# A change to a kernel

A Trainium2 kernel in Tile. Each change is traced through the code before it is run; then its result is given, and at the end why.

## The inputs

From the reference program:

~~~python
D_MODEL = 1024
BATCH = 1
SEQ = 512
DEPTH = 2
N_MIXERS = 2
EXPAND = 2
D_INNER = EXPAND * D_MODEL
M_HEADS = 4
M_HEAD_DIM = D_INNER // M_HEADS
CONV_WIDTH = 4
G_HEADS = 4
G_KEY_DIM = D_INNER // 2
G_KEY_HEAD = G_KEY_DIM // G_HEADS
G_VAL_HEAD = D_INNER // G_HEADS
G_GATE_RANK = 16
G_GATE_TAU = 16.0
G_IN_WIDTH = 2 * G_KEY_DIM + 2 * D_INNER + G_GATE_RANK
CHUNK = 64
NORM_EPS = 1e-6
N_MLSTM_LAYERS = (DEPTH + 1) // 2
N_GLA_LAYERS = DEPTH // 2
kernel_name = 'hybrid_mlstm_gla_sandwich'
_drawn_inputs = setup_inputs
def setup_inputs(seed: int = 0) -> dict:
    key = jax.random.key(seed)
    ks = jax.random.split(key, 24)
    nA, nB, E, D = N_MLSTM_LAYERS, N_GLA_LAYERS, D_INNER, D_MODEL
    def nrm(k, shape, scale=1.0):
        return jax.random.normal(k, shape, jnp.float32) * scale
    f_bias = jnp.linspace(3.0, 6.0, M_HEADS, dtype=jnp.float32)[None, :] + nrm(ks[10], (nA, M_HEADS), 0.1)
    i_bias = nrm(ks[11], (nA, M_HEADS), 0.1)
    return {
        'x': nrm(ks[0], (BATCH, SEQ, D)),
        'pre_norm_w': 1.0 + nrm(ks[1], (DEPTH, D), 0.02),
        'post_norm_w': 1.0 + nrm(ks[2], (DEPTH, D), 0.02),
        'm_w_in': nrm(ks[3], (nA, D, 2 * E), D ** -0.5),
        'm_conv_w': nrm(ks[4], (nA, CONV_WIDTH, E), CONV_WIDTH ** -0.5),
        'm_conv_b': nrm(ks[5], (nA, E), 0.02),
        'm_wq': nrm(ks[6], (nA, M_HEADS, M_HEAD_DIM, M_HEAD_DIM), M_HEAD_DIM ** -0.5),
        'm_wk': nrm(ks[7], (nA, M_HEADS, M_HEAD_DIM, M_HEAD_DIM), M_HEAD_DIM ** -0.5),
        'm_wv': nrm(ks[8], (nA, M_HEADS, M_HEAD_DIM, M_HEAD_DIM), M_HEAD_DIM ** -0.5),
        'm_w_gate': nrm(ks[9], (nA, 3 * E, 2 * M_HEADS), 0.1 * (3 * E) ** -0.5),
        'm_b_gate': jnp.concatenate([i_bias, f_bias], axis=-1),
        'm_norm_w': 1.0 + nrm(ks[12], (nA, E), 0.02),
        'm_skip': 1.0 + nrm(ks[13], (nA, E), 0.02),
        'm_w_out': nrm(ks[14], (nA, E, D), E ** -0.5),
        'g_w_in': nrm(ks[15], (nB, D, G_IN_WIDTH), D ** -0.5),
        'g_w_gate_up': nrm(ks[16], (nB, G_GATE_RANK, G_KEY_DIM), G_GATE_RANK ** -0.5),
        'g_b_gate': nrm(ks[17], (nB, G_KEY_DIM), 0.1),
        'g_norm_w': 1.0 + nrm(ks[18], (nB, E), 0.02),
        'g_w_out': nrm(ks[19], (nB, E, D), E ** -0.5),
    }
def setup_inputs(seed=0):
    import zlib
    import numpy as np
    out = dict(_drawn_inputs(seed))
    spreads = {}
    factors = {}
    for name, (base, spread) in spreads.items():
        noise = np.random.default_rng([zlib.crc32(name.encode()), seed]).standard_normal(out[name].shape)
        drawn = base * np.exp(spread * noise) if base else spread * noise
        out[name] = __import__('jax').numpy.asarray(drawn.astype(out[name].dtype))
    for name, factor in factors.items():
        out[name] = (out[name] * factor).astype(out[name].dtype)
    return out
~~~

## The kernel

This version passes the check below. Parts that the changes do not touch are left out, as marked.

~~~python
from contextlib import ExitStack
import numpy as np
import concourse.bass as bass
import concourse.tile as tile
from concourse import mybir
from concourse._compat import with_exitstack
F32 = mybir.dt.float32
F32R = mybir.dt.float32r
I32 = mybir.dt.int32
AF = mybir.ActivationFunctionType
ALU = mybir.AluOpType
AX = mybir.AxisListType
P = 128
T = 512
D = 1024
E = 2048
KD = D // P
KE = E // P
NH = 4
HT = 4
EPS = 1e-6
NEG = -1.0e30
OFF = [0, 512, 896, 1152]
WID = [512, 384, 256, 128]
SW = 1280
PV_PRE = 0
PV_POST = 16
PV_CW = 32
PV_CB = 96
PV_MNW = 112
PV_SKIP = 128
PV_GB = 144
PV_GNW = 152
PV_BI = 168
PV_BF = 169
NPV = 170
MAX_HALF = 32.0
NT2 = 63
LA = 2
def exact_scores(nc, A, G, qraw, kraw, sq, masks, tmps, pss, mm, lvl_masks):
    for i in range(2):
        nc.sync.dma_start(masks[i], lvl_masks[i])
    e, sc = tmps
    for h in range(NH):
        nc.vector.memset(A[h], 0.0)
        for lv, half in enumerate([256, 128, 64, 32, 16, 8, 4, 2, 1, 0]):
            for i in range(2):
# ... lines 48 to 53 left out
                nc.vector.tensor_sub(e.rearrange("p (b t) -> p b t", t=2 * half), gb,
                                     gb[:, :, half - 1:half].broadcast_to(list(gb.shape)))
                nc.scalar.activation(e, e, AF.Abs)
                nc.scalar.activation(e, e, AF.Exp, scale=-1.0 / 16)
                nc.vector.tensor_mul(sq[i], q, e)
                nc.vector.tensor_mul(sq[2 + i], k, e)
            if half >= P:
                for sb in range(4):
# ... lines 62 to 64 left out
                    t0 = s0 - s0 % (2 * half) + half
                    ps = pss[sb % 2]
                    for i in range(2):
                        mm(ps[:, 0:half], sq[2 + i][:, s0:s0 + P], sq[i][:, t0:t0 + half], i == 0, i == 1)
# ... lines 69 to 71 left out
            m = masks[(lv - 2) // 4][:, (lv - 2) % 4 * P:((lv - 2) % 4 + 1) * P]
            for sb in range(4):
                ps = pss[sb % 2]
                sl = slice(sb * P, (sb + 1) * P)
                for i in range(2):
                    mm(ps[:, 0:P], sq[2 + i][:, sl], sq[i][:, sl], i == 0, i == 1)
                nc.scalar.mul(sc[:, sl], ps[:, 0:P], 1.0 / 16)
                nc.vector.copy_predicated(A[h][:, OFF[sb]:OFF[sb] + P], m, sc[:, sl])
@with_exitstack
def tile_mlstm_gla(ctx, tc, xT, pvec, cst, wg, wvT, w_min, w_qk, w_v, w_mout,
                   w_gqk, w_gr, w_gu, w_gv, w_gz, w_gout, lvl_masks, outT):
    nc = tc.nc
    cp = ctx.enter_context(tc.tile_pool(name="cp", bufs=1))
    wp = ctx.enter_context(tc.tile_pool(name="wp", bufs=3))
    tp = ctx.enter_context(tc.tile_pool(name="tp", bufs=1))
    dp = ctx.enter_context(tc.tile_pool(name="dp", bufs=1, space=bass.MemoryType.DRAM))
    pp = ctx.enter_context(tc.tile_pool(name="pp", bufs=1, space=bass.MemoryType.PSUM))
    ctx.enter_context(tc.manual_schedule(engines={mybir.EngineType.PE, mybir.EngineType.Activation,
                                                  mybir.EngineType.DVE}))
    def t2(name, dt=F32):
        return tp.tile([P, T], dt, tag="t2", bufs=NT2, name=name)
    def t2s(name, n, dt=F32):
        return [t2(f"{name}{i}", dt) for i in range(n)]
    def t5(name, dt=F32):
        return tp.tile([P, SW], dt, tag="t5", bufs=7, name=name)
    def psum(name):
        return pp.tile([P, T], F32, tag="ps", bufs=8, name=name)
    def mm(out, lhsT, rhs, start, stop):
        nc.tensor.matmul(out, lhsT=lhsT, rhs=rhs, start=start, stop=stop)
    HALF = [slice(0, T // 2), slice(T // 2, T)]
    FULL = slice(0, T)
    table = [None]
    def use(name):
        if table[0] != name:
            nc.scalar.preload_act_table_set(name)
            table[0] = name
    LNEXP, SILU = "natural_log_exp_and_others", "silu_and_others"
    def split(hi, lo, src):
        nc.scalar.copy(hi, src)
        nc.vector.tensor_sub(lo, src, hi.bitcast(F32))
    jobs, laters, steps = [], [], []
    def job(fn, *srcs, n=1):
        jobs.append((fn, srcs, n))
    def later(k, fn):
        laters.append([k, fn])
    def load_raw(src):
        raw = wp.tile([P, 1024], F32, tag="raw", name="raw")
        nc.sync.dma_start(raw, src)
        return raw
    def split_chunk(raw, kind):
        if kind == "ring":
            hi = wp.tile([P, 1024], F32R, tag="whi", name="whi")
            lo = wp.tile([P, 1024], F32R, tag="wlo", name="wlo")
        elif kind == "keep":
            hi, lo = t5("khi", F32R)[:, 0:1024], t5("klo", F32R)[:, 0:1024]
        else:
            hi, lo = t2s("khi", 2, F32R), t2s("klo", 2, F32R)
            for i in range(2):
                split(hi[i], lo[i], raw[:, i * T:(i + 1) * T])
            return hi, lo
        split(hi, lo, raw)
        return [hi[:, 0:T], hi[:, T:]], [lo[:, 0:T], lo[:, T:]]
    def part(w, off, n):
        return w[off // T][:, off % T:off % T + n]
    def run_jobs():
        srcs = [x for _, ss, _ in jobs for x in ss]
        raws, ready, used = [], [], 0
        for fn, ss, n in jobs:
            used += len(ss)
            while len(ready) < min(used + LA, len(srcs)):
                while len(raws) < min(len(ready) + 3, len(srcs)):
                    raws.append(load_raw(srcs[len(raws)][0]))
                i = len(ready)
                ready.append(split_chunk(raws[i], srcs[i][1]))
            due = [x for x in laters if x[0] <= 1]
            for x in laters:
# ... lines 148 to 151 left out
            for _ in range(n):
                if steps:
                    steps.pop(0)()
            fn(*ready[used - len(ss):used])
        assert not steps and not laters
        jobs.clear()
    ring = lambda ap: (ap, "ring")
    keep = lambda ap: (ap, "keep")
    use(SILU)
    xt = t2s("x", KD)
    pv = cp.tile([P, NPV], F32, name="pv")
    nc.sync.dma_start(xt[0], xT[0:P])
    nc.sync.dma_start(pv, pvec)
    def col(i, rows=P):
        return pv[0:rows, i:i + 1]
    raw0 = []
    for k in range(1, KD):
        nc.sync.dma_start(xt[k], xT[k * P:(k + 1) * P])
        if k in (1, 5):
            raw0.append(load_raw(w_min[len(raw0)]))
    cs = cp.tile([P, 4 * P + 20], F32, name="cs")
    nc.scalar.dma_start(cs, cst)
    ident = cs[:, 0:P]
    ones_f = cs[:, P:2 * P]
    selg = cs[:, 3 * P:4 * P]
    csr = cp.tile([P, 3 * P + 20], F32R, name="csr")
    ident_r = csr[:, 0:P]
    ones_r = csr[:, P:2 * P]
    mneg_r = csr[:, 2 * P:3 * P]
    sel_r = csr[:, 3 * P:3 * P + 20]
    epst = cp.tile([P, 1], F32, name="epst")
    nc.vector.memset(epst, EPS)
    tiny = cp.tile([P, 1], F32, name="tiny")
    nc.vector.memset(tiny, 1e-37)
    def rstd_of(acc, n, sl=FULL):
        ps = psum("ssq")[:, sl]
        mm(ps, ones_f, acc[:, sl], True, True)
        rs = t2("rs")
        use(LNEXP)
        nc.scalar.activation(rs[:, sl], ps, AF.Ln, bias=epst, scale=1.0 / n)
        nc.scalar.activation(rs[:, sl], rs[:, sl], AF.Exp, scale=-0.5)
        return rs
    def add_square(acc, src, sl=FULL):
        sq = t2("sq")
        nc.scalar.square(sq[:, sl], src)
        if acc is None:
            return sq
        nc.vector.tensor_add(acc[:, sl], acc[:, sl], sq[:, sl])
        return acc
    def proj(ps, chunk, rhi, rlo, start=True, stop=True, sl=FULL):
        whi, wlo = chunk
        n = len(rhi)
        for k in range(n):
            wh, wl = part(whi, k * P, P), part(wlo, k * P, P)
            mm(ps, wh, rhi[k][:, sl], start and k == 0, False)
            mm(ps, wh, rlo[k][:, sl], False, False)
            mm(ps, wl, rhi[k][:, sl], False, stop and k == n - 1)
    def natural(pss, chunk, base, lhi, llo, total):
        whi, wlo = chunk
        for kk in range(2):
            k = base + kk
            wh, wl = whi[kk], wlo[kk]
            for st in range(4):
                tb = slice(st * P, (st + 1) * P)
                mm(pss[st], lhi[k][:, tb], wh, k == 0, False)
                mm(pss[st], lhi[k][:, tb], wl, False, False)
                mm(pss[st], llo[k][:, tb], wh, False, k == total - 1)
    ghi, glo = t2s("ghi", KD, F32R), t2s("glo", KD, F32R)
    first = []
    fps = [psum(f"u0{i}") for i in range(2)]
    def first_mm(i, k):
        (whi, wlo), ps = first[i], fps[i]
        wh, wl = part(whi, k * P, P), part(wlo, k * P, P)
        mm(ps, wh, ghi[k], k == 0, False)
        mm(ps, wh, glo[k], False, False)
        mm(ps, wl, ghi[k], False, k == KD - 1)
    accx = None
    for k in range(KD):
        nc.scalar.activation(ghi[k], xt[k], AF.Identity, scale=col(PV_PRE + k))
        nc.vector.scalar_tensor_tensor(glo[k], xt[k], col(PV_PRE + k), ghi[k].bitcast(F32),
                                       op0=ALU.mult, op1=ALU.subtract)
        if k in (1, 5):
            first.append(split_chunk(raw0[len(first)], "ring"))
        if k >= 1:
            for kk in ([0, 1] if k == 1 else [k]):
                first_mm(0, kk)
        if k >= 5:
            for kk in (range(6) if k == 5 else [k]):
                first_mm(1, kk)
    for k in range(KD):
        accx = add_square(accx, xt[k])
    nc.vector.tensor_copy(csr[:, 0:3 * P], cs[:, 0:3 * P])
    nc.vector.tensor_copy(csr[:, 3 * P:], cs[:, 4 * P:])
    wgs = t2("wgs")[:, 0:384].rearrange("p (a b) -> p a b", b=8)
    wgr = t2("wgr", F32R).rearrange("p (a b) -> p a b", b=16)
    wur = t2("wur", F32R)[:, 0:256].rearrange("p (a b) -> p a b", b=16)
    nc.scalar.dma_start(wgs, wg)
    hhi, hlo = t2s("hhi", KD, F32R), t2s("hlo", KD, F32R)
    uc_d = dp.tile([KE, P, T], F32, name="uc_d")
    gacc = psum("gacc")
    gcount = [0]
    def gate_add(w, hi, lo):
        for r in (hi, lo):
            mm(gacc[0:16, :], w, r, gcount[0] == 0, gcount[0] == 95)
            gcount[0] += 1
    A = [None] * NH
    V = [None] * NH
    st = {}
    uh, ul, ch, cl, q, kq = ({} for _ in range(6))
    def u_evac(n, src):
        uh[n], ul[n] = t2("uhi", F32R), t2("ulo", F32R)
        split(uh[n], ul[n], src)
        c = t2("conv")
        nc.scalar.activation(c, src, AF.Identity, bias=col(PV_CB + n), scale=col(PV_CW + 48 + n))
        for j in range(1, 4):
            nc.vector.scalar_tensor_tensor(c[:, j:], src[:, 0:T - j], col(PV_CW + 16 * (3 - j) + n),
                                           c[:, j:], op0=ALU.mult, op1=ALU.add)
        def act():
            uc = t2("uc")
            use(SILU)
            nc.scalar.activation(uc, c, AF.Silu)
            nc.sync.dma_start(uc_d[n], uc)
            ch[n], cl[n] = t2("chi", F32R), t2("clo", F32R)
            split(ch[n], cl[n], uc)
        later(1, act)
    def u_scaled(n, ps):
        u = t2("u32")
        nc.vector.tensor_mul(u, ps, st["rsx"])
        u_evac(n, u)
    def h_step(k):
        hf = t2("hf")
        nc.vector.scalar_tensor_tensor(hf, xt[k], col(PV_PRE + k), st["rsx"], op0=ALU.mult, op1=ALU.mult)
        split(hhi[k], hlo[k], hf)
    def u_job(n):
        def run(chunk):
            ps = psum("u")
            if n < 4:
                proj(ps, chunk, ghi, glo)
                if n == 2:
                    st["rsx"] = rstd_of(accx, D)
                    for i in range(2):
                        u_scaled(i, fps[i])
                u_scaled(n, ps)
                if n == 3:
                    steps.extend([lambda k=k: h_step(k) for k in range(KD)])
            else:
                proj(ps, chunk, hhi, hlo)
                u_evac(n, ps)
        job(run, ring(w_min[n]))
    def load_fold(h):
        st["wvt", h] = t2s("wvt", 4)
        for et in range(4):
            nc.sync.dma_start(st["wvt", h][et], wvT[h, et])
    def fold(h):
        ps = psum("gf")[:, 0:32].rearrange("p (a b) -> p a b", b=8)
        wt = st["wvt", h]
        for kt in range(4):
            for et in range(4):
                mm(ps[:, kt, :], wt[et][:, kt * P:(kt + 1) * P], wgs[:, 32 + 4 * h + et, :], et == 0, et == 3)
        o = wur[:, 4 * h:4 * h + 4, :]
        nc.scalar.copy(o[:, :, 0:8], ps)
        nc.vector.tensor_sub(o[:, :, 8:16], ps, o[:, :, 0:8].bitcast(F32))
        if h == 0:
            nc.scalar.copy(wgr[:, :, 0:8], wgs[:, 0:32, :])
            nc.vector.tensor_sub(wgr[:, :, 8:16], wgs[:, 0:32, :], wgr[:, :, 0:8].bitcast(F32))
    def v_evac(h, pss):
        V[h] = t2s(f"V{h}", 4)
        for i in range(4):
            vs = tp.tile([P, 1], F32, tag="vs", bufs=4, name="vs")
            vr = t2("vr")
            nc.scalar.activation(vr, pss[i], AF.Copy, accum_out=vs)
            vm = tp.tile([P, 1], F32, tag="vm", bufs=4, name="vm")
            nc.vector.tensor_scalar_mul(vm, vs, -1.0 / T)
            nc.vector.tensor_scalar_add(V[h][i], vr, vm)
    def v_job(h, c):
        def run(chunk):
            if c == 0:
                st["v"] = [psum("v") for _ in range(4)]
            pss = st["v"]
            natural(pss, chunk, 2 * c, [uh[4 * h + i] for i in range(4)], [ul[4 * h + i] for i in range(4)], 4)
            if c == 1:
                for i in range(4):
                    gate_add(wur[:, 4 * h + i, :], uh[4 * h + i], ul[4 * h + i])
                later(2 if h else 1, lambda: v_evac(h, pss))
        job(run, ring(w_v[2 * h + c]))
    def qk_job(h, which, c):
        d = (q, kq)[which]
        def run(chunk):
            whi, wlo = chunk
            for e in range(2):
                n = 4 * h + 2 * c + e
                ps = psum("qk")
                for k in range(4):
                    wh, wl = part(whi, k * 256 + e * P, P), part(wlo, k * 256 + e * P, P)
                    mm(ps, wh, ch[4 * h + k], k == 0, False)
                    mm(ps, wh, cl[4 * h + k], False, False)
                    mm(ps, wl, ch[4 * h + k], False, k == 3)
                d[n] = t2("qkh", F32R), t2("qkl", F32R)
                split(*d[n], ps)
            def gates():
                for e in range(2):
                    n = 4 * h + 2 * c + e
                    gate_add(wgr[:, 16 * which + n, :], *d[n])
            later(2, gates)
        job(run, ring(w_qk[which, 2 * h + c]))
    def score(h):
        A[h] = t5(f"A{h}")
        for sb in range(4):
            ps = psum("sc")
            ts = slice(sb * P, T)
            sl = slice(sb * P, (sb + 1) * P)
            o = ps[:, 0:WID[sb]]
            for i in range(4):
                n = 4 * h + i
                mm(o, kq[n][0][:, sl], q[n][0][:, ts], i == 0, False)
                mm(o, kq[n][0][:, sl], q[n][1][:, ts], False, False)
                mm(o, kq[n][1][:, sl], q[n][0][:, ts], False, i == 3)
            nc.scalar.mul(A[h][:, OFF[sb]:OFF[sb] + WID[sb]], o, float(T) ** -0.5)
    zs = [None] * KE
    znext = [0]
    raw_z = []
    def z_job(n=1):
        i = znext[0]
        znext[0] += 1
        def run(chunk):
            ps = psum("z")
            proj(ps, chunk, hhi, hlo)
            def evac():
                zs[i] = t2(f"z{i}")
                nc.scalar.copy(zs[i], ps)
                raw_z.append(i)
            later(1, evac)
        job(run, ring(w_min[16 + i]), n=n)
    def silu_z():
        use(SILU)
        for i in raw_z:
            nc.scalar.activation(zs[i], zs[i], AF.Silu)
        raw_z.clear()
    load_fold(0)
    for h in range(NH):
        if h:
            job(lambda h=h: load_fold(h), n=0)
        for i in range(4):
            if 4 * h + i >= 2:
                u_job(4 * h + i)
        job(lambda h=h: fold(h))
        for c in range(2):
            v_job(h, c)
        if h:
            job(lambda h=h: score(h - 1))
        for which in range(2):
            for c in range(2):
                qk_job(h, which, c)
    R16 = 16
    br = tp.tile([P, T], F32R, tag="br", name="br")
    ac = cp.tile([P, 4 * R16], F32, name="ac")
    g = {}
    def rows(name):
        g[name] = t2(name)[0:R16, :]
        return g[name]
    def gates1():
        nc.vector.memset(br.bitcast(F32), 0.0)
        nc.vector.memset(rows("zr"), 0.0)
        nc.scalar.copy(rows("gs"), gacc[0:16, :])
    def gates2():
        ips, fps = psum("ips"), psum("fps")
        mm(fps[0:R16, :], selg[0:16, 16:32], g["gs"], True, True)
        mm(ips[0:R16, :], selg[0:16, 0:16], g["gs"], True, True)
        gi, ab, lf = rows("gi"), rows("ab"), rows("lf")
        nc.scalar.activation(ab, fps[0:R16, :], AF.Abs, bias=col(PV_BF, R16))
        nc.vector.tensor_scalar(lf, fps[0:R16, :], scalar1=col(PV_BF, R16), scalar2=0.0,
                                op0=ALU.add, op1=ALU.min)
        use(LNEXP)
        nc.scalar.activation(ab, ab, AF.Exp, scale=-1.0)
        nc.scalar.activation(ab, ab, AF.Ln, bias=1.0)
        nc.scalar.activation(gi, ips[0:R16, :], AF.Identity, bias=col(PV_BI, R16))
        nc.vector.tensor_sub(lf, lf, ab)
        mrow, fm, gl, ar, bb = (rows(n) for n in ("mrow", "fm", "gl", "ar", "bb"))
        nc.vector.tensor_tensor(fm.rearrange("p (b t) -> p b t", t=P), lf.rearrange("p (b t) -> p b t", t=P),
                                selg[0:R16, 32:36].unsqueeze(2).broadcast_to([R16, 4, P]), op=ALU.mult)
        nc.vector.tensor_tensor_scan(gl, fm, g["zr"], 0.0, op0=ALU.add, op1=ALU.add)
        nc.vector.tensor_sub(ar, gi, gl)
        nc.vector.tensor_tensor_scan(mrow, lf, gi, 0.0, op0=ALU.add, op1=ALU.max)
        nc.vector.tensor_sub(bb, gl, mrow)
        nc.vector.tensor_scalar_max(mrow, mrow, -51.0)
    def gates3():
        nc.scalar.copy(br[0:16, :], g["bb"])
        nc.scalar.copy(br[64:80, :], g["mrow"])
        nc.vector.tensor_sub(br[32:48, :], g["bb"], br[0:16, :].bitcast(F32))
        nc.vector.tensor_sub(br[96:112, :], g["mrow"], br[64:80, :].bitcast(F32))
        aps = psum("aps")
        for sb in range(4):
            nc.tensor.transpose(aps[:, sb * R16:(sb + 1) * R16], g["ar"][:, sb * P:(sb + 1) * P],
                                ident[0:R16, 0:R16])
        nc.vector.tensor_copy(ac, aps[:, 0:4 * R16])
    yhi, ylo = [None] * KE, [None] * KE
    S, VS, EM = {}, {}, {}
    def split_scores(h):
        S[h] = t5("shi", F32R), t5("slo", F32R)
        split(*S[h], A[h])
    W = {}
    def decay(h):
        use(LNEXP)
        W[h] = t5("w")
        for sb in range(4):
            ps = psum("dm")
            j = 4 * h + sb
            n = WID[sb]
            mm(ps[:, 0:n], sel_r[0:112, j:j + 1].broadcast_to([112, P]), br[0:112, sb * P:T], True, False)
            mm(ps[:, 0:P], ident_r, mneg_r, False, True)
            nc.scalar.activation(W[h][:, OFF[sb]:OFF[sb] + n], ps[:, 0:n], AF.Exp,
                                 bias=ac[:, sb * R16 + j:sb * R16 + j + 1])
        mps = psum("mps")
        mm(mps, sel_r[0:112, 16 + h:17 + h].broadcast_to([112, P]), br[0:112, :], True, True)
        EM[h] = t2("em")
        nc.scalar.activation(EM[h], mps, AF.Exp, scale=-1.0)
    def weigh(h):
        nc.vector.tensor_mul(A[h], A[h], W[h])
    def split_v(h):
        VS[h] = t2s("vhi", 4, F32R), t2s("vlo", 4, F32R)
        for i in range(4):
            split(VS[h][0][i], VS[h][1][i], V[h][i])
    def attend(ps, h, vt):
        vs = slice(vt * P, (vt + 1) * P)
        (shi, slo), (vhi, vlo) = S[h], VS[h]
        for sb in range(4):
            o = ps[:, sb * P:T]
            sl = slice(OFF[sb], OFF[sb] + WID[sb])
            mm(o, vhi[sb][:, vs], shi[:, sl], sb == 0, False)
            mm(o, vhi[sb][:, vs], slo[:, sl], False, False)
            mm(o, vlo[sb][:, vs], shi[:, sl], False, sb == 3)
    HC, ACC, E2 = {}, {}, {}
    def m_num(h):
        den = psum("den")
        shi, slo = S[h]
        for sb in range(4):
            sl = slice(OFF[sb], OFF[sb] + WID[sb])
            mm(den[:, sb * P:T], ones_r, shi[:, sl], sb == 0, False)
            mm(den[:, sb * P:T], ones_r, slo[:, sl], False, sb == 3)
        ad = t2("ad")
        nc.scalar.activation(ad, den, AF.Abs)
        nc.vector.tensor_max(ad, ad, EM[h])
        E2[h] = t2("e2")
        nc.scalar.activation(E2[h], ad, AF.Square, scale=EPS ** 0.5)
        HC[h] = t2s("hc", 4)
        sqs = []
        for vt in range(4):
            n = 4 * h + vt
            ps = psum("num")
            attend(ps, h, vt)
            sqs.append(t2("sq"))
            nc.scalar.square(sqs[vt], ps)
            nc.vector.scalar_tensor_tensor(HC[h][vt], ps, col(PV_MNW + n), zs[n], op0=ALU.mult, op1=ALU.mult)
# ... lines 505 to 507 left out
    def load_uc(n):
        st["uc", n] = t2("ucr")
        nc.sync.dma_start(st["uc", n], uc_d[n])
    def m_skip(h, vt):
        n = 4 * h + vt
        if vt < 2:
            load_uc(n + 2)
        nc.vector.scalar_tensor_tensor(zs[n], st["uc", n], col(PV_SKIP + n), zs[n], op0=ALU.mult, op1=ALU.mult)
    def m_rstd(h):
        ps = psum("ssq")
        mm(ps, ones_f, ACC[h], True, True)
        rs = t2("rs")
        use(LNEXP)
        nc.vector.scalar_tensor_tensor(rs, ps, 1.0 / T, E2[h], op0=ALU.mult, op1=ALU.add)
        nc.scalar.activation(rs, rs, AF.Ln, bias=tiny)
        nc.scalar.activation(rs, rs, AF.Exp, scale=-0.5)
        st["rs", h] = rs
    def g_rstd(h):
        st["rs", h] = rstd_of(ACC[h], T)
    def m_y(h, vts):
        for vt in vts:
            nc.vector.tensor_mul(HC[h][vt], HC[h][vt], st["rs", h])
        for vt in vts:
            nc.vector.tensor_add(HC[h][vt], HC[h][vt], zs[4 * h + vt])
    def y_split(h, vts):
        for vt in vts:
            n = 4 * h + vt
            yhi[n], ylo[n] = t2(f"yhi{n}", F32R), t2(f"ylo{n}", F32R)
            split(yhi[n], ylo[n], HC[h][vt])
    z_job()
    job(lambda: (score(NH - 1), gates1()))
    job(gates2)
    z_job()
    z_job()
    job(gates3)
    z_job()
    job(lambda: (decay(0), weigh(0), split_scores(0), split_v(0)))
    z_job()
    job(lambda: (decay(1), weigh(1), split_scores(1), load_uc(0), load_uc(1)))
    z_job()
    z_job()
    def head_steps(h):
        m_rstd(h)
        if h + 2 < NH:
            decay(h + 2)
            steps.extend([lambda: (weigh(h + 2), split_scores(h + 2)), lambda: None])
        if h + 1 < NH:
            split_v(h + 1)
        m_y(h, (0, 1))
        steps.extend([lambda: (m_y(h, (2, 3)), y_split(h, (0, 1))), lambda: y_split(h, (2, 3))])
    for h in range(NH - 1):
        job(silu_z, n=0)
        job(lambda h=h: (m_num(h), [m_skip(h, vt) for vt in range(4)]))
        z_job()
        job(lambda h=h: head_steps(h))
        z_job()
        z_job()
        job(lambda h=h: [load_uc(4 * h + 4 + i) for i in range(2)], n=0)
    job(silu_z, n=0)
    job(lambda: (m_num(NH - 1), [m_skip(NH - 1, vt) for vt in range(4)]))
    OUT = {}
    NF = 3
    def out_full(src, n):
        def run(chunk):
            for half in range(2):
                OUT["ps", n, half] = psum("op")[:, HALF[half]]
                proj(OUT["ps", n, half], chunk, yhi[0:8], ylo[0:8], True, False, HALF[half])
        job(run, ring(src[2 * n]))
    def out_job(src, n, c, half, after=None):
        sl = HALF[half]
        def run(chunk):
            r = slice(8 * c, 8 * c + 8)
            if c == 0:
                OUT["ps", n, half] = psum("op")[:, sl]
            ps = OUT["ps", n, half]
            assert c == 0 or all(yhi[r])
            proj(ps, chunk, yhi[r], ylo[r], c == 0, c == 1, sl)
            if c == 1:
                if n == 0 and half == 0:
                    OUT["o"] = t2s("o", KD)
                nc.scalar.copy(OUT["o"][n][:, sl], ps)
                OUT["acc", half] = add_square(OUT["acc", half] if n else None, ps, sl)
            if after:
                after()
        job(run, ring(src[2 * n + c]))
    def residual(layer, half, src, done):
        sl = HALF[half]
        xr = {}
        def load(k):
            if k < KD:
                xr[k] = t2("xr")[:, sl]
                nc.sync.dma_start(xr[k], src(k)[:, sl])
        def rstd():
            OUT["rs", half] = rstd_of(OUT["acc", half], D, sl)
            load(0)
            load(1)
        def add(k):
            o = OUT["o"][k][:, sl]
            nc.vector.scalar_tensor_tensor(o, o, col(PV_POST + 8 * layer + k), OUT["rs", half][:, sl],
                                           op0=ALU.mult, op1=ALU.mult)
            if k:
                done(k - 1, OUT["o"][k - 1][:, sl], sl)
            nc.vector.tensor_add(o, o, xr[k])
            load(k + 2)
            if k == KD - 1:
                done(k, o, sl)
        return rstd, add
    def out_stage(src, early, after_half):
        out_full(src, 0)
        job(early)
        for n in range(1, NF):
            out_full(src, n)
        for half in range(2):
            for n in range(KD):
                if n >= NF:
                    out_job(src, n, 0, half)
                out_job(src, n, 1, half, after_half if (n, half) == (0, 1) else None)
    x1_d = dp.tile([KD, P, T], F32, name="x1_d")
# ... lines 626 to 628 left out
    def x1_done(k, x1, sl):
        if ghi2[k] is None:
            ghi2[k], glo2[k] = t2(f"g2h{k}", F32R), t2(f"g2l{k}", F32R)
        nc.scalar.activation(ghi2[k][:, sl], x1, AF.Identity, scale=col(PV_PRE + 8 + k))
        nc.vector.scalar_tensor_tensor(glo2[k][:, sl], x1, col(PV_PRE + 8 + k),
                                       ghi2[k][:, sl].bitcast(F32), op0=ALU.mult, op1=ALU.subtract)
        acc2[sl.start] = add_square(acc2.get(sl.start), x1, sl)
        nc.sync.dma_start(x1_d[k][:, sl], x1)
    def after_half0():
        rstd, add = residual(0, 0, x_rows, x1_done)
        steps.append(rstd)
        steps.extend([lambda k=k: add(k) for k in range(KD)])
# ... lines 641 to 661 left out
    rst = tp.tile([96, T], F32R, tag="br", name="rst")
    rs1 = cp.tile([P, T], F32, name="rs1")
    rcol = cp.tile([P, 4], F32, name="rcol")
    def low_rank(half):
        sl = HALF[half]
        ps = psum("rps")[0:96, sl]
        for k in range(KD):
            lw = wrst[k // 4][:, k % 4].rearrange("p a b c -> p (a b c)")
            mm(ps, lw, ghi2[k][:, sl], k == 0, False)
            mm(ps, lw, glo2[k][:, sl], False, k == KD - 1)
        st["rps", half] = ps
    def low_rank_evac(half):
        sl = HALF[half]
        r = t2("r")[0:96, sl]
        nc.vector.tensor_mul(r, st["rps", half], rs1[0:96, sl])
        nc.scalar.copy(rst[:, sl], r)
        nc.vector.tensor_sub(rst[32:64, sl], r[32:64], rst[32:64, sl].bitcast(F32))
    def pre_rstd(half):
        sl = HALF[half]
        ps = psum("ssq")[:, sl]
        mm(ps, ones_f, acc2[sl.start][:, sl], True, True)
        use(LNEXP)
        nc.scalar.activation(rs1[:, sl], ps, AF.Ln, bias=epst, scale=1.0 / D)
        nc.scalar.activation(rs1[:, sl], rs1[:, sl], AF.Exp, scale=-0.5)
    def rstd_columns():
        ps = psum("rc")
        for i in range(4):
            nc.tensor.transpose(ps[:, i * P:(i + 1) * P], rs1[:, i * P:(i + 1) * P], ident)
        nc.vector.tensor_copy(rcol, ps.rearrange("p (a b) -> p a b", b=P)[:, :, 0])
    G = [None] * 8
    nref = cp.tile([P, 8], F32, name="nref")
    psc, nsc, pbi, nbi = (cp.tile([P, 8], F32, name=f"gx{i}") for i in range(4))
    def gate_up(j):
        ps = psum("gu")
        mm(ps, guw[j // 4][0:96, j % 4 * P:(j % 4 + 1) * P], rst, True, True)
        ax, mn = t2("ax"), t2("mn")
        nc.scalar.activation(ax, ps, AF.Abs, bias=col(PV_GB + j))
        nc.vector.tensor_scalar(mn, ps, scalar1=col(PV_GB + j), scalar2=0.0, op0=ALU.add, op1=ALU.min)
        use(LNEXP)
        nc.scalar.activation(ax, ax, AF.Exp, scale=-1.0)
        nc.scalar.activation(ax, ax, AF.Ln, bias=1.0)
# ... lines 703 to 714 left out
    sqk = [None] * 2
    def gqk(which, j, chunk, sl=FULL):
        raw = (qraw, kraw)[which]
        if raw[j] is None:
            raw[j] = t2("qkraw")
        ps = psum("gqk")[:, sl]
        proj(ps, chunk, ghi2, glo2, True, True, sl)
        return lambda: nc.vector.tensor_mul(raw[j][:, sl], ps, rs1[:, sl])
    def gscale(which, j):
        e = t2("e")
        use(LNEXP)
        if which == 0:
            nc.scalar.activation(e, G[j], AF.Exp, scale=psc[:, j:j + 1], bias=pbi[:, j:j + 1])
        else:
            nc.scalar.activation(e, G[j], AF.Exp, scale=nsc[:, j:j + 1], bias=nbi[:, j:j + 1])
        if j < 4 and sqk[j // 2] is None:
            sqk[j // 2] = t2s(f"sqk{j // 2}", 4)
        nc.vector.tensor_mul(sqk[j // 2 % 2][2 * which + j % 2], (qraw, kraw)[which][j], e)
    def gscore(h):
        sq = sqk[h % 2]
        A[h] = t5(f"GA{h}")
        for sb in range(4):
            ps = psum("gsc")
            o = ps[:, 0:WID[sb]]
            for i in range(2):
                mm(o, sq[2 + i][:, sb * P:(sb + 1) * P], sq[i][:, sb * P:T], i == 0, i == 1)
            nc.scalar.mul(A[h][:, OFF[sb]:OFF[sb] + WID[sb]], o, 1.0 / 16)
            d = A[h][:, OFF[sb]:OFF[sb] + P]
            nc.gpsimd.affine_select(d, d, pattern=[[1, P]], compare_op=ALU.is_ge, fill=0.0, base=0,
                                    channel_multiplier=-1)
    kept = {}
    def kept_a(w, j, kind):
        def run(chunk):
            kept[w, j] = chunk
            later(1, gqk(w, j, chunk, HALF[0]))
        job(run, (w_gqk[w, j], kind), n=2)
    def kept_b(w, j):
        job(lambda: later(2, gqk(w, j, kept[w, j], HALF[1])))
# ... lines 753 to 773 left out
    def full_qk(w, j, after):
        def run(chunk):
            ev = gqk(w, j, chunk)
            later(1, lambda: (ev(), after and after()))
        job(run, ring(w_gqk[w, j]))
# ... lines 779 to 792 left out
    def gv_job(h, c):
        def run(chunk):
            if c == 0:
                st["gv", h] = [psum("gv") for _ in range(4)]
            pss = st["gv", h]
            natural(pss, chunk, 2 * c, ghi2, glo2, 8)
            if c == 3:
                def evac():
                    VS[h] = t2s("gvhi", 4, F32R), t2s("gvlo", 4, F32R)
                    for i in range(4):
                        hi, lo = VS[h][0][i], VS[h][1][i]
                        nc.scalar.activation(hi, pss[i], AF.Identity, scale=rcol[:, i:i + 1])
                        nc.vector.scalar_tensor_tensor(lo, pss[i], rcol[:, i:i + 1], hi.bitcast(F32),
                                                       op0=ALU.mult, op1=ALU.subtract)
                later(1, evac)
        job(run, ring(w_gv[h, c]))
    mx = cp.tile([P, 1], F32, name="mx")
    mx1 = cp.tile([1, 1], F32, name="mx1")
    wide = cp.tile([1, 1], I32, name="wide")
    def range_test():
        mxp = psum("mxp")
        nc.tensor.transpose(mxp[0:1, 0:P], mx, ident)
        nc.vector.reduce_max(mx1, mxp[0:1, 0:P], axis=AX.X)
        nc.vector.tensor_scalar(wide, mx1, scalar1=MAX_HALF, scalar2=None, op0=ALU.is_gt)
    def branch():
        pss = [psum("lv") for _ in range(2)]
        for ps in pss:
            nc.vector.memset(ps[:, 0:1], 0.0)
        flag = nc.values_load(wide[0:1, 0:1], min_val=0, max_val=1)
        with tc.If(flag):
            exact_scores(nc, A, G, qraw, kraw, sqk[0], [t.bitcast(I32) for t in sqk[1][0:2]], sqk[1][2:4],
                         pss, mm, lvl_masks)
        table[0] = None
    def g_att(h):
        pt = t2s("pt", 4)
        acc = None
        for vt in range(4):
            n = 4 * h + vt
            ps = psum("o")
            attend(ps, h, vt)
            nc.vector.scalar_tensor_tensor(pt[vt], ps, col(PV_GNW + n), zs[n], op0=ALU.mult, op1=ALU.mult)
            acc = add_square(acc, ps)
        HC[h], ACC[h] = pt, acc
    def g_y(h, vt):
        n = 4 * h + vt
        y = HC[h][vt]
        nc.vector.tensor_mul(y, y, st["rs", h])
        if vt:
            y_split(h, [vt - 1])
        if vt == 3:
            y_split(h, [3])
    def gz_job(n):
        def run(chunk):
            ps = psum("gz")
            proj(ps, chunk, ghi2, glo2)
            zs[n] = t2(f"gz{n}")
            nc.vector.tensor_mul(zs[n], ps, rs1)
            def act():
                use(SILU)
                nc.scalar.activation(zs[n], zs[n], AF.Silu)
            later(1, act)
        job(run, ring(w_gz[n]))
# ... lines 855 to 869 left out
        job(lambda h=h: g_att(h))
# ... lines 871 to 876 left out
    def early1():
        g_rstd(NH - 1)
        steps.extend([lambda v=v: (g_y(NH - 1, v), g_y(NH - 1, v + 1)) for v in (0, 2)])
    def x_done(k, x, sl):
        nc.sync.dma_start(outT[k * P:(k + 1) * P, sl], x)
    x1_rows = lambda k: x1_d[k]
    def after_half1():
        rstd, add = residual(1, 0, x1_rows, x_done)
        steps.append(rstd)
        steps.extend([lambda k=k: add(k) for k in range(KD)])
# ... lines 887 to 890 left out
def _host(inputs):
    a = {k: np.ascontiguousarray(np.asarray(v)) for k, v in inputs.items()}
    cc = np.ascontiguousarray
    out = {}
    out["xT"] = cc(a["x"].reshape(T, D).T)
    pm = lambda v: v.reshape(-1, P).T
    c1 = lambda v: np.concatenate([np.repeat(v, 4), np.zeros(P - 16, np.float32)])[:, None]
    bg = a["m_b_gate"].reshape(8)
    out["pvec"] = cc(np.concatenate([
        pm(a["pre_norm_w"]), pm(a["post_norm_w"]), pm(a["m_conv_w"]), pm(a["m_conv_b"]),
        pm(a["m_norm_w"]), pm(a["m_skip"]), pm(a["g_b_gate"]), pm(a["g_norm_w"]),
        c1(bg[:4]), c1(bg[4:])], axis=1))
    cst = np.zeros((P, 4 * P + 20), np.float32)
    cst[:, 0:P] = np.eye(P)
    cst[:, P:2 * P] = 1.0
    s, t = np.meshgrid(np.arange(P), np.arange(P), indexing="ij")
    cst[:, 2 * P:3 * P] = np.where(t < s, NEG, 0.0)
    for h in range(4):
        for sb in range(4):
            j = 4 * h + sb
            for base in (0, 8):
                cst[base + h, 3 * P + j] = 1.0
                cst[base + 4 + h, 3 * P + 16 + j] = 1.0
            cst[j, 3 * P + 32:3 * P + 36] = (np.arange(4) >= sb)
            cst[j, 4 * P + j] = 1.0
            cst[32 + j, 4 * P + j] = 1.0
        cst[64 + 4 * h, 4 * P + 16 + h] = 1.0
        cst[96 + 4 * h, 4 * P + 16 + h] = 1.0
    out["cst"] = cst
    out["wg"] = cc(a["m_w_gate"].reshape(48, P, 8).transpose(1, 0, 2))
    wv = a["m_wv"].reshape(4, 512, 512)
    out["wvT"] = cc(wv.transpose(0, 2, 1).reshape(4, 4, P, 512))
    colc = lambda w, kt, n: cc(w.reshape(kt, P, w.shape[1] // n, n).transpose(2, 1, 0, 3).reshape(-1, P, kt * n))
    rowc = lambda w: cc(w.reshape(w.shape[0] // 256, 2, P, w.shape[1]).transpose(0, 2, 1, 3).reshape(-1, P, 1024))
    out["w_min"] = colc(a["m_w_in"].reshape(D, 2 * E), 8, P)
    out["w_qk"] = np.stack([np.concatenate([colc(a[n].reshape(4, 512, 512)[h], 4, 256) for h in range(4)])
                            for n in ("m_wq", "m_wk")])
    out["w_v"] = np.concatenate([rowc(wv[h]) for h in range(4)])
    outc = lambda w: cc(w.reshape(2, 8, P, 8, P).transpose(3, 0, 2, 1, 4).reshape(16, P, 1024))
    out["w_mout"] = outc(a["m_w_out"].reshape(E, D))
    gw = a["g_w_in"].reshape(D, 6160)
    out["w_gqk"] = np.stack([colc(gw[:, 0:1024], 8, P), colc(gw[:, 1024:2048], 8, P)])
    out["w_gr"] = cc(gw[:, 6144:].reshape(8, P, 16).transpose(1, 0, 2))
    out["w_gu"] = cc(a["g_w_gate_up"].reshape(16, 1024))
    out["w_gv"] = np.stack([rowc(cc(gw[:, 2048 + 512 * h:2048 + 512 * (h + 1)])) for h in range(4)])
    out["w_gz"] = colc(gw[:, 4096:6144], 8, P)
    out["w_gout"] = outc(a["g_w_out"].reshape(E, D))
    lm = np.zeros((8, P, P), np.int32)
    for i, half in enumerate([64, 32, 16, 8, 4, 2, 1]):
        lm[i] = (s // (2 * half) == t // (2 * half)) & (s % (2 * half) < half) & (t % (2 * half) >= half)
    lm[7] = s == t
    out["lvl_masks"] = lm.reshape(2, 4, P, P).transpose(0, 2, 1, 3).reshape(2, P, 4 * P)
    return {k: cc(v) for k, v in out.items()}
_INS = ["xT", "pvec", "cst", "wg", "wvT", "w_min", "w_qk", "w_v", "w_mout",
        "w_gqk", "w_gr", "w_gu", "w_gv", "w_gz", "w_gout", "lvl_masks"]
def kernel(**inputs):
    import concourse.bacc as bacc
    from concourse.bass_utils import run_bass_kernel_spmd
    host = _host(inputs)
    nc = bacc.Bacc("TRN2", target_bir_lowering=False, num_devices=1)
    arrays, args = {}, []
    for name in _INS:
        arr = host[name]
        arrays[f"in_{name}"] = arr
        args.append(nc.dram_tensor(f"in_{name}", arr.shape, mybir.dt.from_np(arr.dtype), kind="ExternalInput").ap())
    args.append(nc.dram_tensor("out_dram", (D, T), F32, kind="ExternalOutput").ap())
    with tile.TileContext(nc) as tc:
        tile_mlstm_gla(tc, *args)
    r = run_bass_kernel_spmd(nc, [arrays], core_ids=[0])
    return np.ascontiguousarray(r.results[0]["out_dram"].T).reshape(1, T, D)
~~~

## The check

Each version is built for the chip and then run in the instruction-level simulator with its race detector on. The run must end, and the outputs must be finite and agree with the reference within bounds. A version can fail by a data race, a semaphore race, a deadlock, NaN or inf, wrong values, a read of memory that it has not written, or a refusal by the build. The simulator fills memory that was never written with NaN and refuses most reads of bytes that still belong to an earlier tile. Tile gives a tile its slot at its first write; tiles of one tag take their slots in the order in which the code first writes them, while other ready work may be reordered; a deadlock over slots is found when the kernel is built.

## Change 1, to the kernel above

~~~diff
--- before.py
+++ after.py
@@ -78,7 +78,7 @@
                 nc.scalar.mul(sc[:, sl], ps[:, 0:P], 1.0 / 16)
                 nc.vector.copy_predicated(A[h][:, OFF[sb]:OFF[sb] + P], m, sc[:, sl])
 @with_exitstack
-def tile_mlstm_gla(ctx, tc, xT, pvec, cst, wg, wvT, w_min, w_qk, w_v, w_mout,
+def tile_mlstm_gla(ctx, tc, xT, pvec, cst, wg, wgv, w_min, w_qk, w_v, w_mout,
                    w_gqk, w_gr, w_gu, w_gv, w_gz, w_gout, lvl_masks, outT):
     nc = tc.nc
     cp = ctx.enter_context(tc.tile_pool(name="cp", bufs=1))
@@ -160,15 +160,16 @@
     use(SILU)
     xt = t2s("x", KD)
     pv = cp.tile([P, NPV], F32, name="pv")
-    nc.sync.dma_start(xt[0], xT[0:P])
-    nc.sync.dma_start(pv, pvec)
+    nc.scalar.dma_start(pv, pvec)
     def col(i, rows=P):
         return pv[0:rows, i:i + 1]
-    raw0 = []
-    for k in range(1, KD):
+    raw0 = [wp.tile([P, 1024], F32, tag="raw", name="raw") for _ in range(2)]
+    for k in range(KD):
         nc.sync.dma_start(xt[k], xT[k * P:(k + 1) * P])
-        if k in (1, 5):
-            raw0.append(load_raw(w_min[len(raw0)]))
+        if k in (0, 2):
+            nc.sync.dma_start(raw0[0][:, k * 256:k * 256 + T], w_min[0][:, k * 256:k * 256 + T])
+        if k == 4:
+            nc.sync.dma_start(raw0[1], w_min[1])
     cs = cp.tile([P, 4 * P + 20], F32, name="cs")
     nc.scalar.dma_start(cs, cst)
     ident = cs[:, 0:P]
@@ -183,6 +184,11 @@
     nc.vector.memset(epst, EPS)
     tiny = cp.tile([P, 1], F32, name="tiny")
     nc.vector.memset(tiny, 1e-37)
+    warm = t2("warm", F32R)
+    nc.vector.memset(warm.bitcast(F32), 0.0)
+    wps = psum("warm")
+    for _ in range(12):
+        mm(wps, warm[:, 0:P], warm, True, True)
     def rstd_of(acc, n, sl=FULL):
         ps = psum("ssq")[:, sl]
         mm(ps, ones_f, acc[:, sl], True, True)
@@ -225,16 +231,21 @@
         mm(ps, wh, ghi[k], k == 0, False)
         mm(ps, wh, glo[k], False, False)
         mm(ps, wl, ghi[k], False, k == KD - 1)
+    def split_half(raw, hl, i):
+        sl = slice(i * T, (i + 1) * T)
+        split(hl[0][:, sl], hl[1][:, sl], raw[:, sl])
+    wfirst = [[wp.tile([P, 1024], F32R, tag=t, name=t) for t in ("whi", "wlo")] for _ in range(2)]
+    first = [[[w[:, 0:T], w[:, T:]] for w in hl] for hl in wfirst]
     accx = None
     for k in range(KD):
         nc.scalar.activation(ghi[k], xt[k], AF.Identity, scale=col(PV_PRE + k))
         nc.vector.scalar_tensor_tensor(glo[k], xt[k], col(PV_PRE + k), ghi[k].bitcast(F32),
                                        op0=ALU.mult, op1=ALU.subtract)
-        if k in (1, 5):
-            first.append(split_chunk(raw0[len(first)], "ring"))
-        if k >= 1:
-            for kk in ([0, 1] if k == 1 else [k]):
-                first_mm(0, kk)
+        if k in (0, 3):
+            split_half(raw0[0], wfirst[0], k // 3)
+        if k == 5:
+            split(*wfirst[1], raw0[1])
+        first_mm(0, k)
         if k >= 5:
             for kk in (range(6) if k == 5 else [k]):
                 first_mm(1, kk)
@@ -242,9 +253,8 @@
         accx = add_square(accx, xt[k])
     nc.vector.tensor_copy(csr[:, 0:3 * P], cs[:, 0:3 * P])
     nc.vector.tensor_copy(csr[:, 3 * P:], cs[:, 4 * P:])
-    wgs = t2("wgs")[:, 0:384].rearrange("p (a b) -> p a b", b=8)
+    wgs = t2("wgs")[:, 0:256].rearrange("p (a b) -> p a b", b=8)
     wgr = t2("wgr", F32R).rearrange("p (a b) -> p a b", b=16)
-    wur = t2("wur", F32R)[:, 0:256].rearrange("p (a b) -> p a b", b=16)
     nc.scalar.dma_start(wgs, wg)
     hhi, hlo = t2s("hhi", KD, F32R), t2s("hlo", KD, F32R)
     uc_d = dp.tile([KE, P, T], F32, name="uc_d")
@@ -252,15 +262,38 @@
     gcount = [0]
     def gate_add(w, hi, lo):
         for r in (hi, lo):
-            mm(gacc[0:16, :], w, r, gcount[0] == 0, gcount[0] == 95)
+            mm(gacc[0:16, :], w, r, gcount[0] == 0, False)
             gcount[0] += 1
+    vg = cp.tile([P, NH, 4, 8], F32, name="vg")
+    vmean = cp.tile([P, 4 * NH], F32, name="vmean")
+    junk = t2("junk")
+    def v_gate(h, g):
+        w = tp.tile([P, T], F32, tag="t2", bufs=NT2, name="wv")
+        nc.sync.dma_start(w, wgv[h, g:g + 1, :].broadcast_to([P, T]))
+        return w
+    def v_gate_sum(h, g):
+        for i in range(4):
+            nc.vector.scalar_tensor_tensor(junk, V[h][i], 1.0, st["wv", h, g], op0=ALU.mult, op1=ALU.mult,
+                                           accum_out=vg[:, h, i, g:g + 1])
+        if g + 4 < 8:
+            st["wv", h, g + 4] = v_gate(h, g + 4)
+    def v_gates(h):
+        for g in range(4):
+            st["wv", h, g] = v_gate(h, g)
+        steps.extend([lambda g=g: v_gate_sum(h, g) for g in range(8)])
+    def v_gates_end():
+        for h in range(1, NH):
+            nc.vector.tensor_add(vg[:, 0], vg[:, 0], vg[:, h])
+        for i in range(4):
+            mm(gacc[0:8, i * P:(i + 1) * P], vg[:, 0, i, :], ident, False, i == 3)
     A = [None] * NH
     V = [None] * NH
     st = {}
     uh, ul, ch, cl, q, kq = ({} for _ in range(6))
-    def u_evac(n, src):
+    def u_split(n, src):
         uh[n], ul[n] = t2("uhi", F32R), t2("ulo", F32R)
         split(uh[n], ul[n], src)
+    def u_conv(n, src):
         c = t2("conv")
         nc.scalar.activation(c, src, AF.Identity, bias=col(PV_CB + n), scale=col(PV_CW + 48 + n))
         for j in range(1, 4):
@@ -274,10 +307,13 @@
             ch[n], cl[n] = t2("chi", F32R), t2("clo", F32R)
             split(ch[n], cl[n], uc)
         later(1, act)
-    def u_scaled(n, ps):
-        u = t2("u32")
-        nc.vector.tensor_mul(u, ps, st["rsx"])
-        u_evac(n, u)
+    def u_scaled(ns, pss):
+        us = t2s("u32", len(ns))
+        for u, ps in zip(us, pss):
+            nc.vector.tensor_mul(u, ps, st["rsx"])
+        for n, u in zip(ns, us):
+            u_split(n, u)
+        steps.extend([lambda n=n, u=u: u_conv(n, u) for n, u in zip(ns, us)])
     def h_step(k):
         hf = t2("hf")
         nc.vector.scalar_tensor_tensor(hf, xt[k], col(PV_PRE + k), st["rsx"], op0=ALU.mult, op1=ALU.mult)
@@ -289,40 +325,22 @@
                 proj(ps, chunk, ghi, glo)
                 if n == 2:
                     st["rsx"] = rstd_of(accx, D)
-                    for i in range(2):
-                        u_scaled(i, fps[i])
-                u_scaled(n, ps)
-                if n == 3:
+                    u_scaled([0, 1, 2], fps + [ps])
+                else:
+                    u_scaled([3], [ps])
                     steps.extend([lambda k=k: h_step(k) for k in range(KD)])
             else:
                 proj(ps, chunk, hhi, hlo)
-                u_evac(n, ps)
+                u_split(n, ps)
+                u_conv(n, ps)
         job(run, ring(w_min[n]))
-    def load_fold(h):
-        st["wvt", h] = t2s("wvt", 4)
-        for et in range(4):
-            nc.sync.dma_start(st["wvt", h][et], wvT[h, et])
-    def fold(h):
-        ps = psum("gf")[:, 0:32].rearrange("p (a b) -> p a b", b=8)
-        wt = st["wvt", h]
-        for kt in range(4):
-            for et in range(4):
-                mm(ps[:, kt, :], wt[et][:, kt * P:(kt + 1) * P], wgs[:, 32 + 4 * h + et, :], et == 0, et == 3)
-        o = wur[:, 4 * h:4 * h + 4, :]
-        nc.scalar.copy(o[:, :, 0:8], ps)
-        nc.vector.tensor_sub(o[:, :, 8:16], ps, o[:, :, 0:8].bitcast(F32))
-        if h == 0:
-            nc.scalar.copy(wgr[:, :, 0:8], wgs[:, 0:32, :])
-            nc.vector.tensor_sub(wgr[:, :, 8:16], wgs[:, 0:32, :], wgr[:, :, 0:8].bitcast(F32))
     def v_evac(h, pss):
         V[h] = t2s(f"V{h}", 4)
         for i in range(4):
-            vs = tp.tile([P, 1], F32, tag="vs", bufs=4, name="vs")
-            vr = t2("vr")
-            nc.scalar.activation(vr, pss[i], AF.Copy, accum_out=vs)
-            vm = tp.tile([P, 1], F32, tag="vm", bufs=4, name="vm")
-            nc.vector.tensor_scalar_mul(vm, vs, -1.0 / T)
-            nc.vector.tensor_scalar_add(V[h][i], vr, vm)
+            nc.scalar.activation(V[h][i], pss[i], AF.Copy, accum_out=vmean[:, 4 * h + i:4 * h + i + 1])
+        c = vmean[:, 4 * h:4 * h + 4]
+        nc.vector.tensor_scalar_mul(c, c, -1.0 / T)
+        v_gates(h)
     def v_job(h, c):
         def run(chunk):
             if c == 0:
@@ -330,10 +348,8 @@
             pss = st["v"]
             natural(pss, chunk, 2 * c, [uh[4 * h + i] for i in range(4)], [ul[4 * h + i] for i in range(4)], 4)
             if c == 1:
-                for i in range(4):
-                    gate_add(wur[:, 4 * h + i, :], uh[4 * h + i], ul[4 * h + i])
                 later(2 if h else 1, lambda: v_evac(h, pss))
-        job(run, ring(w_v[2 * h + c]))
+        job(run, ring(w_v[2 * h + c]), n=1 if h else 3)
     def qk_job(h, which, c):
         d = (q, kq)[which]
         def run(chunk):
@@ -387,14 +403,12 @@
         for i in raw_z:
             nc.scalar.activation(zs[i], zs[i], AF.Silu)
         raw_z.clear()
-    load_fold(0)
+    nc.scalar.copy(wgr[:, :, 0:8], wgs)
+    nc.vector.tensor_sub(wgr[:, :, 8:16], wgs, wgr[:, :, 0:8].bitcast(F32))
     for h in range(NH):
-        if h:
-            job(lambda h=h: load_fold(h), n=0)
         for i in range(4):
             if 4 * h + i >= 2:
                 u_job(4 * h + i)
-        job(lambda h=h: fold(h))
         for c in range(2):
             v_job(h, c)
         if h:
@@ -410,6 +424,7 @@
         g[name] = t2(name)[0:R16, :]
         return g[name]
     def gates1():
+        v_gates_end()
         nc.vector.memset(br.bitcast(F32), 0.0)
         nc.vector.memset(rows("zr"), 0.0)
         nc.scalar.copy(rows("gs"), gacc[0:16, :])
@@ -470,7 +485,10 @@
     def split_v(h):
         VS[h] = t2s("vhi", 4, F32R), t2s("vlo", 4, F32R)
         for i in range(4):
-            split(VS[h][0][i], VS[h][1][i], V[h][i])
+            hi, lo = VS[h][0][i], VS[h][1][i]
+            vm = vmean[:, 4 * h + i:4 * h + i + 1]
+            nc.scalar.activation(hi, V[h][i], AF.Identity, bias=vm)
+            nc.vector.scalar_tensor_tensor(lo, V[h][i], vm, hi.bitcast(F32), op0=ALU.add, op1=ALU.subtract)
     def attend(ps, h, vt):
         vs = slice(vt * P, (vt + 1) * P)
         (shi, slo), (vhi, vlo) = S[h], VS[h]
@@ -917,9 +935,10 @@
         cst[64 + 4 * h, 4 * P + 16 + h] = 1.0
         cst[96 + 4 * h, 4 * P + 16 + h] = 1.0
     out["cst"] = cst
-    out["wg"] = cc(a["m_w_gate"].reshape(48, P, 8).transpose(1, 0, 2))
+    mg = a["m_w_gate"].reshape(48, P, 8)
+    out["wg"] = cc(mg[:32].transpose(1, 0, 2))
+    out["wgv"] = cc(a["m_w_gate"].reshape(3, 4, 512, 8)[2].transpose(0, 2, 1))
     wv = a["m_wv"].reshape(4, 512, 512)
-    out["wvT"] = cc(wv.transpose(0, 2, 1).reshape(4, 4, P, 512))
     colc = lambda w, kt, n: cc(w.reshape(kt, P, w.shape[1] // n, n).transpose(2, 1, 0, 3).reshape(-1, P, kt * n))
     rowc = lambda w: cc(w.reshape(w.shape[0] // 256, 2, P, w.shape[1]).transpose(0, 2, 1, 3).reshape(-1, P, 1024))
     out["w_min"] = colc(a["m_w_in"].reshape(D, 2 * E), 8, P)
@@ -941,7 +960,7 @@
     lm[7] = s == t
     out["lvl_masks"] = lm.reshape(2, 4, P, P).transpose(0, 2, 1, 3).reshape(2, P, 4 * P)
     return {k: cc(v) for k, v in out.items()}
-_INS = ["xT", "pvec", "cst", "wg", "wvT", "w_min", "w_qk", "w_v", "w_mout",
+_INS = ["xT", "pvec", "cst", "wg", "wgv", "w_min", "w_qk", "w_v", "w_mout",
         "w_gqk", "w_gr", "w_gu", "w_gv", "w_gz", "w_gout", "lvl_masks"]
 def kernel(**inputs):
     import concourse.bacc as bacc
~~~

### Trace

1. Inventory, in diff order.
- Signature: `wvT` becomes `wgv`.
- Prologue: `pv` moves to the scalar queue. `raw0` becomes two "raw" tiles, the first filled in two 512-column halves.
- Warm-up: one t2 tile, one "ps" bank, 12 matmuls.
- First matmuls: `split_half`, `wfirst` (tags "whi", "wlo"), and `first_mm(0, k)` for every k.
- `wgs` shrinks to 256 columns and `wur` goes. `wgr` is filled before the jobs.
- `gate_add` never stops its group. New are `vg` [128,4,4,8], `vmean` [128,16], `junk`, the `v_gate*` functions and `v_gates_end`.
- `u_evac` splits into `u_split` and `u_conv`; `u_scaled` puts convs into `steps`.
- `load_fold` and `fold` go. `v_evac` stores raw V and calls `v_gates`. `v_job` gets n=3 for h=0.
- `gates1` calls `v_gates_end` first. `split_v` adds the negated mean.
- Host: `wg` shrinks and `wgv` [4,8,512] is added.

2. Prologue loads. Does `raw0[0][:, k * 256:k * 256 + T]` cover the tile? k=0 gives 0:512 and k=2 gives 512:1024. `split_half(raw0[0], wfirst[0], k // 3)` gives half 0 at k=0 and half 1 at k=3. `first_mm(0, k)` reads columns k*128, so half 0 for k=0..3 and half 1 from k=4, after its split. Set 1 is split at k=5, and `range(6)` follows it. The rings have bufs=3 and two tiles are open. Closed by the k=3 split preceding k=4.

3. Warm-up. `nc.vector.memset(warm.bitcast(F32), 0.0)` writes all 512 columns before 12 matmuls [128,128]x[128,512] into one 2 KiB bank, each with start True. Nobody reads `wps`. With `fps` and `gacc` that makes at most four of eight banks at that stage. Closed by the full memset.

4. Gate weights. `wgs` is 256 = 32*8 columns, and the host sends `mg[:32]` as [128,32,8]. `wgr` is 32*16 = 512 columns, with both halves written before the jobs. `qk_job` reads `wgr[:, 16 * which + n, :]`, at most index 31. The shapes agree.

5. `gacc` accumulation. Gate adds are now 4 heads * 2 * 2 * 2 * 2 = 64, where the old 95 counted 96 with the 32 V adds. The first has start True and covers all 512 columns of rows 0:16. `mm(gacc[0:8, i * P:(i + 1) * P], vg[:, 0, i, :], ident, False, i == 3)` has K=128, M=8, N=128. It adds vg[p,g] at column i*128+p, the right transpose. The written bits are set there, so it adds. The Trainium skill's page "PSUM — Partial Sum Buffer" states that `last_mm` has no observable effect, so the missing stop on rows 8:16 changes no data. `selg` sums rows g and 8+g, so one contribution in 0:8 suffices.

6. Job schedule, first trips. `run_jobs` is partly left out (lines 148 to 151), just where laters are decremented and due ones presumably run. The counts below take `later(k)` as due k jobs on, which the printed `x[0] <= 1` implies. J1=u2, J2=u3, J3 and J4=v (n=3), J5..J8=qk, J9=u4.
- J1 leaves steps c0,c1,c2. J2 pops c0, then appends c3 and h0..h7.
- J3 pops c1,c2,c3. J4 runs acts 1..3 and pops h0,h1,h2.
- J5 runs `v_evac(0)`, appending eight V sums behind h3..h7, and pops h3. `ch[0..3]` exist for qk.
- J6, J7, J8 pop h4,h5,h6. J9 pops h7 and then `proj` reads `hhi[0..7]`.
The margin is zero, but every tile has been written.

7. Middle trips. Head 0's sums g0..g7 are popped in J10..J17. Head 1's `v_evac` is due at J16 (later 2 from J14), and its sums run J18..J25. Head 2: v jobs J24,J25, score J26, evac at J27, sums J27..J34. Every head so far finishes before the next evac or soon after it.

8. Last trip. Head 3: u jobs J31..J34, v jobs J35,J36, `score(2)` J37, qk J38..J41, `z_job` J42, `(score(NH - 1), gates1())` J43, `gates2` J44. Does `v_gate_sum(3, 7)` run before `gates1`? `later(2 if h else 1, lambda: v_evac(h, pss))` is registered in J36, so it is due at J38. Steps are empty then, and `v_gates(3)` appends g0..g7. Each job has n=1:
- J38 g0, J39 g1, J40 g2, J41 g3, J42 g4, J43 g5.
- J43 then calls its function, with g6 and g7 still in `steps`. They would run at J44 and J45.
`gates1` begins with `v_gates_end()`, whose `nc.vector.tensor_add(vg[:, 0], vg[:, 0], vg[:, h])` at h=3 covers all 4*8 columns. Columns g=6,7 of `vg[:, 3]` have no writer before that instruction. `vg` is a `cp` tile with no memset. The only writer is `accum_out=vg[:, h, i, g:g+1]`, which comes later in code order, so Tile makes the write wait for the read and not the reverse. Neither an extra job nor n above 1 lies between J38 and J43.

9. Consequence. Those 8 floats per partition (4 blocks, 2 gates) hold the simulator's NaN fill. The add puts NaN into `vg[:, 0, :, 6:8]`, and the four matmuls carry it into `gacc` rows 6 and 7. Multiplication by zeros does not remove it: `mm(fps[0:R16, :], selg[0:16, 16:32], g["gs"], ...)` contracts over all 16 rows, and 0*NaN is NaN, so all gate rows are contaminated.

10. Slots. Could a t2 deadlock stop the build earlier? `wur` and the lasting `wgs` go and `junk` arrives. The four `wvt` are replaced by four `wv`, and `vr` is gone. Around J34 live: hhi/hlo 16, V 12, q/kq 16, uh/ul 8, ch/cl 6, wgr and junk 2, plus conv and uc, hence about 62 of 63. Head 2's `wv` are consumed by then. The old version additionally held `wgs` and `wvt` through those u jobs, so the peak is no higher. At J38 uh/ul and q/kq of head 2 are released, giving room for V and wv. Closed by counting.

11. V path. `v_evac` writes `V[h][i]` with `accum_out` into `vmean`, scaled by -1/512; `split_v` adds it through `bias=vm` and `op0=ALU.add`. The gate sum uses raw V, as the gates need. `wgv[h, g]` matches `reshape(3, 4, 512, 8)[2].transpose(0, 2, 1)`. The `wv` DMA broadcasts its source, which the Trainium skill's page "DMA: Bandwidth & Descriptors" allows (a source may repeat). Whether `accum_out` of this op sums by addition is not shown; it matters only after step 8.

12. Forecast. The firm fault is the schedule shortfall of two steps: `v_gates_end` consumes head 3's g=6,7 before they are computed, on every schedule, since DVE order is the code order. It is caused by an unwritten read, but that memory was never another tile's and is NaN-filled, so what should be met is NaN on the way, at the `vg` add or in the gates. A report phrased as an unwritten read is the nearest alternative. The remaining doubt lies in the omitted `run_jobs` lines.

Verdict before the run: it produces NaN or inf (chance of passing: 5 in 100).

### Result

The version read memory that it had not written, or went out of bounds.

~~~text
RuntimeError: Attempt to read data for sbuf tensor vg_255 (id: 68) accessed memory that's partially uninitialized
~~~

## Trying a fix

Step 8 found it: the partially uninitialized `vg_255` is `vg`, read by `v_gates_end` at h=3 with columns 6 and 7 unwritten. The repair must supply two more pops before `gates1`; `n=2` on the last two jobs does so and adds no tile.

~~~diff
--- before.py
+++ after.py
@@ -553,6 +553,6 @@
             yhi[n], ylo[n] = t2(f"yhi{n}", F32R), t2(f"ylo{n}", F32R)
             split(yhi[n], ylo[n], HC[h][vt])
-    z_job()
-    job(lambda: (score(NH - 1), gates1()))
+    z_job(n=2)
+    job(lambda: (score(NH - 1), gates1()), n=2)
     job(gates2)
     z_job()
~~~

J38 to J41 pop g0 to g3, J42 pops g4 and g5, and J43 pops g6 and g7 before its function calls `gates1`. All eight columns of `vg[:, 3]` are then written before the add. The last four sums allocate no tile, so slot order stays. Hidden until now are the meaning of `accum_out` and the `gacc` group, stopped only by the last matmul of `v_gates_end`; both look sound, which leaves moderate doubt. Chance of passing: 85 in 100.

The patched version passed the check.

The run confirms that two more pops before `gates1` are enough in the simulator; the patched version was not run on a chip. The patch cures the fault: all eight columns are now summed rather than merely filled. It gives up only the one-step-per-job pacing of head 3's last four sums. The pop count rests on left-out lines 148 to 151, as step 12 noted. Popping two steps in each of head 3's four `qk_job`s was another place, but it was not tried, and `qk_job` would first need a way to pass `n` on.

## Why change 1 failed

The rule is the code's own: work put into `steps` has happened only once a job has popped it, and a function that reads its product directly has to come after the pops that run that work. Tile orders accesses by the order in which the code issues them, so it cannot supply a write that is issued after the read. The refusal of the read is the check's rule.

Before the change nothing was queued here: `v_job` called `gate_add` for the V terms itself, in a job ahead of `gates1`.

On a chip the result would be at fault too: the code adds leftover bytes instead of head 3's sums for g=6 and 7, which enter `gacc` and the gates.

The trace in hindsight. The cause was right, but the predicted manifestation was not. Step 8 decided it, and its count of six pops out of eight holds.

Step 12 is false in "what should be met is NaN on the way": the run stopped at the read, so step 9's NaN chain was never reached. Step 12 itself listed the unwritten read only as the nearest alternative.

Steps 6 to 8 rest on the left-out countdown in `run_jobs`; the message and the pass of the patched version fit it. Step 10's "about 62 of 63" is an estimate, but both versions got past the build, so no slot deadlock arose. The patched version keeps the `accum_out` lines and the `gacc` group, whose one stopping matmul writes only rows 0:8 of the last 128 columns; its pass settles the doubt about both for the simulator.

To carry over. When a change queues work that is popped a fixed number per job, count the pops between the last enqueue and the consumer against the steps then queued, for the last head in particular, because fewer jobs may lie between its enqueue and the consumer.
